# A change to a kernel

A Trainium2 kernel in raw Bass. Each change is traced through the code before it is run; then its result is given, and at the end why.

## The inputs

From the reference program:

~~~python
D_MODEL = 2048
BATCH = 1
SEQ = 256
DEPTH = 2
GRID_W = 64
A_HEAD_DIM = 128
A_WIDTH = D_MODEL // 2
A_HEADS = A_WIDTH // A_HEAD_DIM
HGRN_CHUNK = 64
B_WIDTH = D_MODEL // 2
B_GROUP_DIM = 128
B_GROUPS = B_WIDTH // B_GROUP_DIM
B_CHUNK = 128
IN0_COLS = 5 * A_WIDTH + 2 * B_WIDTH
MIX0_WIDTH = A_WIDTH + B_WIDTH
C_HEAD_DIM = 128
C_Q_HEADS = D_MODEL // C_HEAD_DIM
C_KV_HEADS = C_Q_HEADS // 4
C_GROUP = C_Q_HEADS // C_KV_HEADS
C_Q_BLOCK = 128
ROPE_THETA = 10000.0
IN1_COLS = (C_Q_HEADS + 2 * C_KV_HEADS) * C_HEAD_DIM
MIX1_WIDTH = C_Q_HEADS * C_HEAD_DIM
D_FF = 5632
CONV_W = 3
N_EVEN = (DEPTH + 1) // 2
N_ODD = DEPTH // 2
ALPHA = (2.0 * DEPTH) ** 0.25
BETA = (8.0 * DEPTH) ** -0.25
LN_EPS = 1e-5
RMS_EPS = 1e-6
DEPTH_2 = 1
D_RNN = 2048
RNN_BLOCKS = 16
RNN_BLOCK_W = D_RNN // RNN_BLOCKS
CONV_W_2 = 4
LRU_C = 8.0
HEAD_DIM = 128
HEADS_PER_GROUP = 8
DILATED_GROUPS = ((128, 1), (512, 4), (2048, 16))
N_GROUPS = len(DILATED_GROUPS)
ATTN_BLOCK = 128
def setup_inputs(seed=0):
    out = dict(first_inputs(seed))
    for name, value in second_inputs(seed + 1).items():
        if name != "x":
            out[name + "_2"] = value
    return out
def setup_inputs(seed=0):
    import zlib
    import numpy as np
    out = dict(_drawn_inputs(seed))
    spreads = {}
    factors = {'hgrn_lb_table': 4.589,
     'hgrn_norm_g': 8.0,
     'gmlp_ln_g': 8.0,
     'gmlp_ln_b': 8.0,
     'gmlp_bias': 8.0,
     'q_norm_g': 8.0,
     'k_norm_g': 8.0,
     'ffn_conv_b': 3.836,
     'b_rg_2': 8.0,
     'b_ig_2': 8.0,
     'ln_post_g_2': 3.938}
    for name, (base, spread) in spreads.items():
        noise = np.random.default_rng([zlib.crc32(name.encode()), seed]).standard_normal(out[name].shape)
        drawn = base * np.exp(spread * noise) if base else spread * noise
        out[name] = __import__('jax').numpy.asarray(drawn.astype(out[name].dtype))
    for name, factor in factors.items():
        out[name] = (out[name] * factor).astype(out[name].dtype)
    return out
~~~

## The kernel

This version passes the check below. Parts that the changes do not touch are left out, as marked.

~~~python
import math
from contextlib import ExitStack
import numpy as np
import concourse.bass as bass
from concourse import mybir
from concourse.alu_op_type import AluOpType as ALU
F32 = mybir.dt.float32
F32R = mybir.dt.float32r
I32 = mybir.dt.int32
ACT = mybir.ActivationFunctionType
AX = mybir.AxisListType.X
P = 128
T = 256
DM = 2048
MT = DM // P
# ... lines 16 to 18 left out
HT = 1024 // P
# ... lines 20 to 24 left out
SEG = 64
NSEG = T // SEG
# ... lines 27 to 43 left out
PIECES = [(0, 1), (1, 1)] + [(k, 2) for k in range(2, MT, 2)]
# ... lines 45 to 56 left out
PARS = [("hgrn_lb_table", 3 * HT), ("hgrn_norm_g", HT),
        ("qk_norm_g", (16 + 4) // 2),
        ("ffn_conv_w", 2 * 3 * 2 * FT), ("ffn_conv_b", 2 * 2 * FT),
        ("conv_w_2", 4 * MT), ("conv_b_2", MT), ("b_rg_2", MT), ("b_ig_2", MT),
        ("lru_lambda_2", MT), ("ln_pre_g_2", MT)]
# ... lines 62 to 76 left out
def program(nc, d):
    ctx = ExitStack()
    with ctx:
# ... lines 80 to 91 left out
        X0 = at[0]
        xhl = place("x_hi_lo", [P, MT, 2 * T], F32R)
# ... lines 94 to 105 left out
        nrg = place("rnn_cols", [P, 4 * MT])
# ... lines 107 to 111 left out
        def over(start, pieces):
            out, o = [], start
            for shape in pieces:
                names[0] += 1
                out.append(place(f"over{names[0]}", shape, F32, o))
                o += (4 * int(np.prod(shape[1:])) + 31) // 32 * 32
            return out, o
        acc = ctx.enter_context(nc.psum_tensor("acc", [P, 8, 2 * T], F32))
        (gpad, vpad, gconv, vconv), end = over(W0, [[P, 4, T + 2], [P, 4, T + 2], [P, 4, T], [P, 4, T]])
        assert end <= W0 + WSIZE
        (_, etmp), end = over(W0, [[P, 5 * T], [P, 4, T]])
        assert end <= W0 + WSIZE
        (row_g, row_b), end = over(W0, [[P, DM], [P, DM]])
        assert end <= W0 + WSIZE
# ... lines 126 to 130 left out
        (u_tok,), end = over(U0 + 4 * 64 * T, [[P, 2, DM]])
        assert end <= U0 + 4 * 80 * T
        (pre_squares,), _ = over(U0, [[P, 2, DM]])
        (last_squares,), _ = over(U0 + 4 * 32 * T, [[P, 2, DM]])
        (y_tok,), _ = over(U0 + 4 * 48 * T, [[P, 2, DM]])
        (post_row,), _ = over(U0 + 4 * 80 * T, [[P, DM]])
# ... lines 137 to 179 left out
        def cast_chunk(act, n):
# ... lines 181 to 183 left out
            act.activation(whi[:, n % NHI, :], raw[:, n % NRAW, :], ACT.Copy).then_inc(weights_hi, 1)
# ... lines 185 to 191 left out
        def cast_halves(act, n):
            for h, landed, done in ((0, half_landed[n], half_hi), (1, raw_landed[n], weights_hi)):
                src, hi, _ = half_of(n, h)
                act.wait_ge(landed, 16)
                act.activation(hi, src, ACT.Copy).then_inc(done, 1)
        def split_halves(dve, n):
            for h, landed, done in ((0, half_hi, half_split), (1, weights_hi, weights_split)):
                src, hi, lo = half_of(n, h)
                dve.wait_ge(landed, n + 1)
                dve.tensor_tensor(lo, src, hi.bitcast(F32), ALU.subtract).then_inc(done, 1)
# ... lines 202 to 221 left out
        def multiply(pe, name, moving, ready=None, extra=None, banks_read=None, before_k=None, by_token=()):
            per, nch = 2, NCHUNK_OF[name]
            low_first = bool(before_k)
            for i in range(NTASK[name] // 2):
                for t in range(per):
# ... lines 227 to 230 left out
                    for c in range(nch):
# ... lines 232 to 242 left out
                        first = before_k and (i, t) == (0, 0)
                        for part, places in enumerate(parts_of(n, first, c)):
                            kks = sorted({kk for _f, kk in places})
                            for low in (low_first, not low_first):
                                if first:
# ... lines 248 to 251 left out
                                elif first and c == part == 0 and not low:
# ... lines 253 to 264 left out
        def parts_of(n, first, c):
            if n < 2:
                return [[(f, kk) for kk in range(CK) for f in (2 * h, 2 * h + 1)] for h in range(2)]
            cuts = ((0, 1, 2, CK) if c == 0 else (0, 2, CK)) if first else (0, CK)
# ... lines 269 to 332 left out
        def read_out(dst, bank):
            return nc.vector.tensor_reduce(dst, halves(bank), AX, ALU.add)
# ... lines 335 to 351 left out
        def hi_part(act, q, src, dst=None):
            dst = xhl[:, 4 * q:4 * q + 4, :] if dst is None else dst
            nc.scalar.activation(dst[:, :, 0:T], src, ACT.Copy).then_inc(x_hi, 1)
# ... lines 355 to 361 left out
        def affine(dve, b, at0, n):
# ... lines 363 to 365 left out
            return dve.scalar_tensor_tensor(zp, zp, rst[:, b:b + 1], row_b[:, at0:at0 + n], ALU.mult, ALU.add)
        def group_cols(g):
            return GROUPS[g][0] * P, GROUPS[g][1] * P
        def group_affine(dve, nxt, g, b):
# ... lines 370 to 372 left out
            else:
# ... lines 374 to 377 left out
                o = dve.tensor_tensor(zp, zp, row_b[:, at0:at0 + n], ALU.add)
# ... lines 379 to 398 left out
        def dve_store_attn(i, t, task, n):
            dve, first = nc.vector, ATTN_TILE[2 * i + t]
            dve.wait_ge(chunk_used, n + 1)
            if (i, t) in V_TASK:
                for b in range(2):
                    o = dve.tensor_copy(flat(tiles(first + 2 * b, 2)), acc[:, 4 * t + b, :])
            else:
                for f in range(CF):
                    o = read_out(u[:, first + f, :], 4 * t + f)
            o.then_inc(acc_free, 1)
        def dve_store_half(hf):
            by_feature = dve_store(dil_tile(0, 0) if hf == 0 else None)
            def after(i, t, task, n):
# ... lines 412 to 416 left out
                first = dil_tile(hf, 2 * i + t)
                if (i, t) in V_BY_TOKEN:
                    for b in range(2):
                        o = dve.tensor_copy(flat(tiles(first + 2 * b, 2)), acc[:, 4 * t + b, :])
                else:
                    for f in range(CF):
                        o = read_out(u[:, first + f, :], 4 * t + f)
                o.then_inc(acc_free, 1)
            return after
        def dve_residual(name):
            occ = FEEDS[name][1]
            def after(i, t, task, n):
# ... lines 429 to 432 left out
                for b in range(2):
                    zp = part(b, 512 * q, 512)
                    wait_block(dve, name, q, b, n)
                    o = dve.scalar_tensor_tensor(zp, zp, ALPHA, acc[:, bank0 + b, :], ALU.mult, ALU.add)
# ... lines 437 to 471 left out
        def piece_hi(act, nxt, j):
# ... lines 473 to 478 left out
            else:
                o = act.activation(xhl[:, k:k + n, 0:T], piece_ps(j), ACT.Copy)
# ... lines 481 to 503 left out
        def norm_dve(dve, name):
            nxt = FEEDS[name][0]
            if name == "down1":
                dve.wait_ge(squares, 8)
                dve.tensor_reduce(moments[:, :, 0], parts[:], AX, ALU.add).then_inc(ln_var, 1)
# ... lines 509 to 528 left out
        def norm_act(act, name):
# ... lines 530 to 537 left out
            else:
                cast_chunk(act, CHUNK0[nxt])
                for b in range(2):
# ... lines 541 to 543 left out
                    for q in range(4):
                        act.wait_ge(z_norm, 4 * b + q + 1)
                        act.activation(pre_squares[:, b, 512 * q:512 * q + 512], part(b, 512 * q, 512), ACT.Square,
# ... lines 547 to 621 left out
        def conv(layer, pad, out, i, val, tiles):
# ... lines 623 to 625 left out
            def c(first, f):
                return par[:, bass.ds(first + i * 4 + f, 1)]
            for f in tiles:
                dve.tensor_scalar(out[:, f, :], pad[:, f, 1:T + 1], c(w0 + 2 * FT, f), c(b0, f),
                                  ALU.mult, ALU.add)
            for j in (0, 2):
                dve.drain()
                for f in tiles:
                    o = dve.scalar_tensor_tensor(out[:, f, :], pad[:, f, j:j + T], c(w0 + j * 2 * FT, f),
                                                 out[:, f, :], ALU.mult, ALU.add)
# ... lines 636 to 647 left out
                    if c == 1:
                        nc.vector.drain()
                        nc.vector.wait_ge(hid_ready, layer * FG + i + 1)
                    o = conv(layer, gpad, gconv, i, 0, tiles)
                    if c == 2:
                        o.then_inc(gate_conv, 1)
                elif not isinstance(i, int) or i > 0:
                    value(i - 1, c, tiles)
            def value(i, c, tiles):
                if c == 1:
                    nc.vector.drain()
                o = conv(layer, vpad, vconv, i, 1, tiles)
                if c == 2:
                    o.then_inc(val_conv, 1)
            return between, value
        def act_silu(layer):
            def after(i, t, task, n):
                if t == 1:
                    nc.scalar.wait_ge(gate_conv, layer * FG + i + 1)
                    nc.scalar.activation(gconv[:], gconv[:], ACT.Silu).then_inc(gate_silu, 1)
            return after
        def pool_hidden(layer):
            pool = nc.gpsimd
            for i in loop(pool, FG):
                pool.wait_ge(gate_silu, layer * FG + i + 1)
                pool.wait_ge(val_conv, layer * FG + i + 1)
                pool.tensor_tensor(vconv[:], vconv[:], gconv[:], ALU.mult)
                pool.drain()
                pool.tensor_copy(hid[:, bass.ds(i * 4, 4), 0:T], vconv[:])
                pool.drain()
                pool.tensor_tensor(hid[:, bass.ds(i * 4, 4), T:2 * T], vconv[:],
                                   hid[:, bass.ds(i * 4, 4), 0:T].bitcast(F32), ALU.subtract)\
                    .then_inc(hid_ready, 1)
        def hid_from(layer):
            def ready(pe, c):
                pe.wait_ge(hid_ready, layer * FG + c + 2)
            return ready
        F0, V0, I0, UU0, Q0, G0, K0, L0 = 0, 2 * HT, 3 * HT, 4 * HT, 5 * HT, 6 * HT, 7 * HT, 9 * HT
# ... lines 686 to 692 stand in the diff
        (state, decay), end = over(W0, [[P, 2, 4 * 3, P], [P, 2 * HT, NSEG]])
        assert end <= W0 + 4 * 13 * T
        (_, seg1, fwm), end = over(W0, [[P, 2 * T + 3 * T + 8 * T], [P, T], [P, 4, P]])
        assert end <= W0 + WSIZE
        (_, gm_bias, gm_ws), _ = over(W0, [[P, 5 * T], [P, HT * P], [P, HT, P]])
        (gm_row_g, gm_row_b), end = over(U0 + 4 * Q0 * T, [[P, HT * P], [P, HT * P]])
        assert end <= U0 + 4 * G0 * T
        IN_BY_TOKEN = ((2, 0), (2, 1), (3, 0), (3, 1))
        def v_block(b):
            return u[:, V0 + 4 * b:V0 + 4 * b + 4, :].rearrange("p a n -> p (a n)")
        def i_block(b):
# ... lines 704 to 711 stand in the diff
        def flat(x):
            return x.rearrange("p a n -> p (a n)")
        def utile(first, n, i):
            return u[:, bass.ds(i * n + first, n), :]
        def tiles(first, n=4):
            return u[:, first:first + n, :]
        def segs(t3):
            return t3.rearrange("p a (s c) -> p (a s) c", c=SEG)
        def seg_point(t3, point):
            n = t3.shape[1] * NSEG
            return segs(t3)[:, :, point:point + 1].to_broadcast([P, n, SEG])
        POINTS = ((SEG // 2 - 1, SEG - 1), (SEG // 2, 0))
        def hgrn_in_act(i, t, c):
            act, task, b0 = nc.scalar, 2 * i + t, 4 * (1 - t)
            j = task - 1
            if c == 3 and task == 0:
                act.wait_ge(par_landed, 16)
                act.wait_ge(lb_max, 1)
                act.activation(lbs[:, HT:4 * HT], lbs[:, HT:4 * HT], ACT.Exp).then_inc(lb_exp, 1)
            if c == 1 and 0 <= j < 4:
                act.wait_ge(acc_free, j + 3)
                act.activation(tiles(F0 + 4 * j), tiles(F0 + 4 * j), ACT.Sigmoid).then_inc(hg["sig"], 1)
            if c == 1 and task == 2:
                for dst, row in ((gm_row_g, "gmlp_ln_g"), (gm_row_b, "gmlp_ln_b")):
                    act.dma_start(dst[:], d[row].partition_broadcast(P)).then_inc(gm["rows"], 16)
            if c == 2 and task == 6:
                act.wait_ge(gm["var"], 1)
                act.activation(std, moments[:, :, 1], ACT.Sqrt, bias=eps[:, 0:1]).then_inc(gm["std"], 1)
            if c == 2 and 0 <= task - 3 < 4:
                k = task - 3
                act.wait_ge(hg["ktok_ps"], k + 1)
                for b in range(2):
                    o = act.activation(flat(tiles(L0 + 4 * k + 2 * b, 2)), acc[:, b0 + b, :], ACT.Copy)
                o.then_inc(hg["ktok"], 1)
            if c == 3 and 0 <= j < 4:
                act.wait_ge(hg["key"], j + 1)
                act.activation(tiles(F0 + 4 * j), tiles(F0 + 4 * j), ACT.Ln).then_inc(hg["log"], 1)
            if c == 3 and 0 <= task - 2 < 4:
# ... lines 750 to 753 left out
            if c == 1 and task == 3:
                act.dma_start(flat(bwm[:]), d["con"][:, CON0["bw_mask"]:CON0["bw_mask"] + 4 * P])\
                   .then_inc(hg["masks"], 16)
# ... lines 757 to 760 left out
            if c in (2, 3) and task == 13:
                act.wait_ge(gm["done"], 1)
                hgrn_exps(act, c - 2)
            if c == 1 and GT0 <= j < GT0 + 2:
                act.wait_ge(acc_free, j + 3)
                act.activation(tiles(4 * j), tiles(4 * j), ACT.Silu).then_inc(hg["silu"], 1)
        def hgrn_in_dve(i, t, c):
# ... lines 768 to 780 left out
            if c == 1 and task == 1:
                row = lambda r: lbs[:, r * HT:(r + 1) * HT]
                dve.wait_ge(lb_exp, 1)
                dve.tensor_tensor(row(0), row(1), row(2), ALU.add)
                dve.drain()
                dve.tensor_tensor(row(0), row(0), row(3), ALU.add)
# ... lines 787 to 791 left out
                dve.tensor_scalar(row(1), row(0), -1.0, 1.0, ALU.mult, ALU.add)
                dve.drain()
            if c == 1 and 0 <= k < 4:
# ... lines 795 to 798 left out
                for m in range(4 * k, 4 * k + 4):
                    dve.tensor_tensor_scan(u[:, F0 + m, way], seg1[:], u[:, F0 + m, way], 0.0, ALU.mult, ALU.add)
# ... lines 801 to 803 left out
            if c == 2 and 0 <= j < 4:
                dve.wait_ge(hg["sig"], j + 1)
                for m in range(4 * j, 4 * j + 4):
                    h = m % HT
                    o = dve.tensor_scalar(u[:, F0 + m, :], u[:, F0 + m, :], lbs[:, HT + h:HT + h + 1],
                                          lbs[:, h:h + 1], ALU.mult, ALU.add)
# ... lines 810 to 821 left out
            if c in (2, 3) and task == 6:
# ... lines 823 to 831 left out
                o = dve.scalar_tensor_tensor(vb, vb, rst[:, b:b + 1], gm_row_b[:], ALU.mult, ALU.add)
                if b:
                    o.then_inc(gm["norm"], 1)
            if c in (1, 2) and task == 11:
                if c == 1:
                    dve.wait_ge(gm["con"], 32)
                    dve.wait_ge(gm["out_ps"], 1)
                banks = range(2 * c - 2, 2 * c)
                for b in banks:
                    gated = acc[:, b0 + b, :].rearrange("p (m n t) -> p m n t", m=2, n=2)
                    bias = gm_bias[:, 2 * b * P:2 * (b + 1) * P].rearrange("p (m t) -> p m t", m=2)
                    dve.tensor_tensor(gated, gated, bias.unsqueeze(2).to_broadcast([P, 2, 2, P]), ALU.add)
                dve.drain()
                for b in banks:
                    o = dve.tensor_tensor(flat(tiles(UU0 + 2 * b, 2)), flat(tiles(UU0 + 2 * b, 2)),
                                          acc[:, b0 + b, :], ALU.mult)
                if c == 2:
                    o.then_inc(gm["done"], 1)
# ... lines 850 to 859 left out
        def dve_store_in(i, t, task, n):
            dve, x = nc.vector, t
            if (i, t) not in IN_BY_TOKEN:
                dve.wait_ge(chunk_used, n + 1)
                for f in range(CF):
                    o = read_out(u[:, 4 * task + f, :], 4 * t + f)
                    if task == 13 and f == 1:
                        o.then_inc(hg["emptied"], 1)
# ... lines 868 to 870 left out
            block = v_block if i == 2 else i_block
# ... lines 872 to 878 left out
        def hgrn_in_pool(pool):
            for task in range(1, 6):
                j, k = task - 1, task - 2
                if j < 4:
                    pool.wait_ge(hg["gate"], j + 1)
                    pool.tensor_scalar(tiles(K0 + 4 * j), tiles(F0 + 4 * j), -1.0, 1.0, ALU.mult, ALU.add)\
# ... lines 885 to 887 left out
                    pool.wait_ge(hg["exp"], k + 1)
                    pool.tensor_tensor(tiles(L0 + 4 * k), tiles(L0 + 4 * k), tiles(K0 + 4 * k), ALU.mult)\
                        .then_inc(hg["klast"], 1)
                    pool.drain()
                    pool.tensor_tensor(tiles(K0 + 4 * k), tiles(K0 + 4 * k), etmp[:], ALU.mult)\
                        .then_inc(hg["kmid"], 1)
        def hgrn_in_pe(i, t, c):
            pe, task, b0 = nc.tensor, 2 * i + t, 4 * (1 - t)
            k = task - 3
            if c == 2 and 0 <= k < 4:
                pe.wait_ge(acc_free, task + 2)
                if k == 0:
                    pe.wait_ge(con_landed, 48)
                pe.wait_ge(hg["klast"], k + 1)
                for f in range(4):
                    for b in range(2):
                        x = 2 * f + b
                        o = pe.transpose(acc[:, b0 + x // 4, (x % 4) * P:(x % 4 + 1) * P],
                                         u[:, L0 + 4 * k + f, b * P:(b + 1) * P], ident[:])
                o.then_inc(hg["ktok_ps"], 1)
            if c == 1 and task == 11:
                pe.wait_ge(acc_free, task + 2)
                pe.wait_ge(gm["con"], 32)
                pe.wait_ge(gm["norm"], 1)
                for m in range(HT):
                    for n in range(2):
                        dst = acc[:, b0 + m // 2, (m % 2) * T + n * P:(m % 2) * T + (n + 1) * P]
                        o = pe.matmul(dst, v_block(n)[:, m * P:(m + 1) * P], gm_ws[:, m, :], start=True, stop=True)
                o.then_inc(gm["out_ps"], 1)
            if c == 1 and task == 13:
                pe.wait_ge(acc_free, task + 2)
                hgrn_kv(pe, 0)
        def hgrn_in_read(i, t):
            pe, task = nc.tensor, 2 * i + t
            if 0 <= task - 4 < 4:
                pe.wait_ge(hg["ktok"], task - 3)
            if task == 12:
                pe.wait_ge(gm["done"], 1)
# ... lines 926 to 934 stand in the diff
            act.wait_ge(hg["qdiff"], g + 1)
            act.activation(qmid[:, g % 2], qmid[:, g % 2], ACT.Exp).then_inc(hg["qexp"], 1)
            for dr, last in enumerate((SEG - 1, 0)):
                f = tiles(ftile(g, 2 * dr), 2)
                act.activation(decay[:, ftile(g, 2 * dr):ftile(g, 2 * dr) + 2, :], f[:, :, last:T:SEG], ACT.Exp)
            act.drain()
            for dr in range(2):
# ... lines 942 to 956 stand in the diff
            rn = osq.rearrange("p (b a) n -> p b (a n)", b=4)
            act.activation(rn, acc[:, 4:8, :], ACT.Ln, bias=eps[:, 1:2], scale=1.0 / P)
            act.drain()
            for b in range(2):
                act.activation(osq[:, 4 * b:4 * b + 4, :], osq[:, 4 * b:4 * b + 4, :], ACT.Exp, scale=-0.5)\
                   .then_inc(hg["rn"], 1)
            act.wait_ge(hg["done"], 1)
            hi_part(act, 0, tiles(Q0))
        def hgrn_qdiff(dve, g):
            for dr in range(2):
                f = tiles(ftile(g, 2 * dr), 2)
                o = dve.tensor_tensor(segs(qmid[:, g % 2, 2 * dr:2 * dr + 2, :]), segs(f),
                                      seg_point(f, POINTS[dr][0]), ALU.subtract)
            o.then_inc(hg["qdiff"], 1)
        def hgrn_qmid(dve, g):
            s, q = g % 2, tiles(Q0 + 2 * g, 2)
            dve.wait_ge(hg["qexp"], g + 1)
            for dr in range(2):
                o = dve.tensor_tensor(qmid[:, s, 2 * dr:2 * dr + 2, :], qmid[:, s, 2 * dr:2 * dr + 2, :], q, ALU.mult)
            o.then_inc(hg["qmid"], 1)
# ... lines 977 to 984 stand in the diff
                    if j == 0:
                        o = dve.tensor_copy(st(j), kv)
                    else:
                        o = dve.scalar_tensor_tensor(st(j), st(j - 1), decay[:, ftile(g, a), sg:sg + 1], kv,
                                                     ALU.mult, ALU.add)
                if j < 2:
                    dve.drain()
            o.then_inc(hg["state"], 1)
# ... lines 993 to 1001 stand in the diff
            hgrn_prob(dve, 0)
            for g in range(1, NG):
                hgrn_states(dve, g)
                if g + 1 < NG:
                    dve.wait_ge(hg["score_ps"], g)
                    hgrn_qdiff(dve, g + 1)
# ... lines 1008 to 1018 stand in the diff
                dve.wait_ge(hg["rn"], b + 1)
                for h in range(4 * b, 4 * b + 4):
                    dve.scalar_tensor_tensor(u[:, Q0 + h, :], u[:, Q0 + h, :], pcol("hgrn_norm_g", h), osq[:, h, :],
                                             ALU.mult, ALU.mult)
                dve.drain()
                dve.wait_ge(hg["silu"], 2)
# ... lines 1025 to 1037 stand in the diff
                    f = tiles(ftile(g, 2 * dr), 2)
                    o = pool.tensor_tensor(f, f, tiles(Q0 + 2 * g, 2), ALU.mult)
                o.then_inc(hg["qcum"], 1)
        def hgrn_kv(pe, g):
            for a in range(4):
                for j in range(3):
                    sg = j if a < 2 else NSEG - 1 - j
                    rows, b = slice(SEG * (sg % 2), SEG * (sg % 2) + SEG), sg // 2
                    o = pe.matmul(kv_place(a, sg), u[rows, L0 + ftile(g, a), b * P:(b + 1) * P],
                                  i_block(b)[rows, (2 * g + a % 2) * P:(2 * g + a % 2 + 1) * P], start=True, stop=True)
            o.then_inc(hg["kv_ps"], 1)
        def hgrn_scores(pe, g):
            pe.wait_ge(hg["qmid"], g + 1)
            for a in range(4):
                for b in range(2):
                    i = 2 * a + b
                    o = pe.matmul(acc[:, 4 + i // 4, (i % 4) * P:(i % 4 + 1) * P],
                                  u[:, K0 + ftile(g, a), b * P:(b + 1) * P],
                                  qmid[:, g % 2, a, b * P:(b + 1) * P], start=True, stop=True)
            o.then_inc(hg["score_ps"], 1)
        def hgrn_values(pe, g):
            pe.wait_ge(hg["qcum"], g + 1)
            if g >= 2:
# ... lines 1061 to 1071 stand in the diff
                                      state[:, g % 2, 3 * a + j, :],
                                      u[:, ftile(g, a), sg * SEG:(sg + 1) * SEG], start=False,
                                      stop=(a >= 2 and j == 2))
            o.then_inc(hg["out_ps"], 1)
        def hgrn_pe(pe):
            pe.wait_ge(hg["state"], 1)
            hgrn_kv(pe, 1)
            pe.wait_ge(hg["emptied"], 1)
            hgrn_scores(pe, 0)
            pe.wait_ge(acc_free, TASK0["mix0_out"] + 2)
            for g in range(NG):
                if g + 1 < NG:
# ... lines 1084 to 1094 stand in the diff
                o = nc.tensor.matmul(acc[:, 4 + b, :], ones[:], flat(osq[:, 2 * b:2 * b + 2, :]), start=True, stop=True)
            o.then_inc(hg["ms_ps"], 1)
        def hgrn_read(i, t):
            if (i, t) == (0, 1):
                nc.tensor.wait_ge(hg["rn"], 1)
        (r_sq, r_rn, r_g, r_cos, r_rot, cos1, sin1), end = over(
            U0 + 4 * 24 * T, [[P, 4, T]] * 5 + [[P, T], [P, T]])
        r_lo = place("square_lo", [P, 4, T], F32R, U0 + 4 * 24 * T)
        r_hi = place("square_hi", [P, 4, T], F32R, end)
        ones_r = place("ones_r", [P, P], F32R, end + 4 * 4 * T)
        end += 4 * 4 * T + 4 * P
        (p_row, p_tok, mx, rs), end = over(
            end, [[P, 2, 4, T], [P, 4, 2 * T], [P, 2, 4], [P, 2, 4]])
        assert end <= W0 - 4 * 8 * T
        first_hl = place("attn_hi_lo", [P, 4, 2 * T], F32R, W0 - 4 * 8 * T)
        at_ = {n: sem("at_" + n) for n in (
            "con", "sq", "sq_lo", "ms_ps", "log", "rn", "g", "swap", "cos", "rot", "turned", "score_ps", "max",
            "exp", "prob", "ptok_ps", "ptok", "out_ps", "hi", "lo")}
        NUNIT = 8
        SCALE = float(P) ** -0.5
        NTURN = 5
        def heads(first, j):
            return u[:, bass.ds(j * 4 + first, 4), :]
        def since(i, t, lo, hi):
            j = 2 * i + t - 1 if isinstance(i, int) else i * 2 + (t - 1)
            return j if not isinstance(i, int) or lo <= j < hi else None
        def heads(first, j):
            return u[:, bass.ds(j * 4 + first, 4), :]
        def since(i, t, lo, hi):
            j = 2 * i + t - 1 if isinstance(i, int) else i * 2 + (t - 1)
            return j if not isinstance(i, int) or lo <= j < hi else None
        def flat(x):
            return x.rearrange("p a n -> p (a n)")
        ATTN_TILE = (16, 0, 20, 4, 8, 12)
        TURN_TASK = (0, 1, 3, 4, 5)
        TURN_IN = {1: 0, 2: 1, 4: 2, 5: 3}
        UNIT_IN = {3: 0, 4: 1, 5: 2}
        V_TASK = ((1, 0),)
        SCORE_BANK = (2, 6, 2, 0, 6, 0, 6, 0)
        OUT_BANK = (4, 0, 4, 0, 6, 0, 6, 0)
        AO = CHUNK0["attn_out"]
# ... lines 1136 to 1139 left out
        def v_attn(g, sb):
            return flat(tiles(ATTN_TILE[2] + 2 * sb, 2))[:, g * P:(g + 1) * P]
        def turn_square(act, j):
            act.wait_ge(acc_free, TASK0["attn_in"] + turn_task(j) + 3)
            if j == 0:
                act.activation(ones_r[:], ones[:], ACT.Copy)
            o = act.activation(r_sq[:], turn_four(j), ACT.Square)
            if j < 4:
                act.drain()
                o = act.activation(r_hi[:], r_sq[:], ACT.Copy)
            o.then_inc(at_["sq"], 1)
        def turn_square_lo(dve, j):
            dve.wait_ge(at_["sq"], j + 1)
# ... lines 1153 to 1161 left out
        def turn_log(act, j, bank):
            act.wait_ge(at_["ms_ps"], j + 1)
            act.activation(r_rn[:].rearrange("p (b a) n -> p b (a n)", b=2), acc[:, bank:bank + 2, :],
                           ACT.Ln, bias=eps[:, 1:2], scale=1.0 / P).then_inc(at_["log"], 1)
        def turn_rn(act):
            act.drain()
            act.activation(r_rn[:], r_rn[:], ACT.Exp, scale=-0.5).then_inc(at_["rn"], 1)
# ... lines 1169 to 1172 left out
        def turn_rope(dve, j):
# ... lines 1174 to 1180 left out
            dve.tensor_tensor(four, four, r_cos[:], ALU.add)
            dve.drain()
            dve.wait_ge(at_["rn"], j + 1)
            dve.tensor_tensor(four, four, r_rn[:], ALU.mult).then_inc(at_["turned"], 1)
        def turn_sums(pe, j, bank):
            if j < 4:
                pe.wait_ge(at_["sq_lo"], j + 1)
            else:
                pe.wait_ge(at_["sq"], j + 1)
            parts_of_sum = ((ones_r, r_hi), (ones_r, r_lo)) if j < 4 else ((ones, r_sq),)
            for at, (one, src) in enumerate(parts_of_sum):
                for h in range(2):
                    o = pe.matmul(acc[:, bank + h, :], one[:], flat(src[:, 2 * h:2 * h + 2, :]),
                                  start=(at == 0), stop=(at == len(parts_of_sum) - 1))
            o.then_inc(at_["ms_ps"], 1)
        def attn_scores(pe, n):
# ... lines 1197 to 1201 left out
            o.then_inc(at_["score_ps"], 1)
# ... lines 1203 to 1211 left out
        def attn_max(dve, n):
# ... lines 1213 to 1216 left out
            dve.wait_ge(at_["score_ps"], n + 1)
# ... lines 1218 to 1220 left out
        def attn_prob(dve, n):
# ... lines 1222 to 1225 left out
            dve.tensor_tensor(p_row[:, s], p_row[:, s], rs[:, s, :].unsqueeze(2).to_broadcast([P, 4, T]),
                              ALU.mult).then_inc(at_["prob"], 1)
        def attn_turn(pe, n):
            pe.wait_ge(at_["prob"], n + 1)
# ... lines 1230 to 1234 left out
        def attn_copy(act, n):
            act.wait_ge(at_["ptok_ps"], n + 1)
            if n >= 2:
                act.wait_ge(at_["out_ps"], n - 1)
            for h in range(2):
                o = act.activation(p_tok[:, 2 * (n % 2) + h, :], acc[:, SCORE_BANK[n] + h, :], ACT.Copy)
# ... lines 1241 to 1250 left out
        def attn_values(pe, m):
# ... lines 1252 to 1256 left out
            o.then_inc(at_["out_ps"], 1)
        def attn_hi(act, m):
            act.wait_ge(at_["out_ps"], m + 1)
            act.activation(out_pair(m)[:, :, 0:T], acc[:, OUT_BANK[m], :].rearrange("p (h n) -> p h n", h=2),
                           ACT.Copy).then_inc(x_hi if m % 2 else at_["hi"], 1)
# ... lines 1262 to 1331 left out
        def out_chunk(pe, k):
# ... lines 1333 to 1335 left out
            first, second = [(b, kk) for kk in (0, 1) for b in range(2)], [(b, kk) for kk in (2, 3) for b in range(2)]
            if c == 3:
                second = [(b, kk) for b in range(2) for kk in (2, 3)]
            for at, places in enumerate((first, second)):
                if t == 0:
                    unit_out(pe, 2 * c + at)
                for b, kk in places:
# ... lines 1343 to 1347 left out
                    last = pe.matmul(acc[:, bank + b, :], x_lo_b, w_hi, start=False, stop=(x == MT - 1))
                    if x == MT - 1 and b == 0:
# ... lines 1350 to 1422 left out
        UX0, UG0, XC0, R0, IG0 = 0, MT, 2 * MT, 3 * MT, 4 * MT
        (w_gates,), end = over(W0, [[P, 2, MT, P]])
        assert end <= W0 + WSIZE
        ru = {n: sem("ru_" + n) for n in ("con", "abs", "e", "cols", "conv", "ps", "sig", "tanh", "bsq",
                                          "sqrt", "silu", "done")}
        NSP, TMP = 0, MT
        def rnn_act(i, t, c):
            act, task = nc.scalar, 2 * i + t
            if c == 1 and task == 0:
                act.wait_ge(ru["abs"], 1)
                act.activation(nrg[:, TMP:TMP + MT], nrg[:, TMP:TMP + MT], ACT.Exp, scale=-1.0).then_inc(ru["e"], 1)
# ... lines 1434 to 1461 left out
            if c == 2 and 0 <= q < 4:
                act.wait_ge(acc_free, TASK0["rnn_in"] + 4 + q + 3)
                gq = u[:, UG0 + 4 * q:UG0 + 4 * q + 4, :]
                act.activation(gq, gq, ACT.Silu).then_inc(ru["silu"], 1)
        def rnn_cols(dve, half):
            c = lambda at0: nrg[:, at0:at0 + MT]
            lam = par[:, PAR0["lru_lambda_2"]:PAR0["lru_lambda_2"] + MT]
            sq, ser = c(2 * MT), c(3 * MT)
            if half == 0:
                dve.wait_ge(ru["e"], 1)
                dve.tensor_scalar(c(NSP), c(TMP), 2.0, None, ALU.add)
# ... lines 1473 to 1477 left out
                dve.tensor_tensor(sq, c(TMP), c(TMP), ALU.mult)
                dve.memset(ser, 1.0 / 19)
                dve.drain()
            for k in ((8, 7, 6, 5) if half == 0 else (4, 3, 2, 1, 0)):
                dve.tensor_tensor(ser, ser, sq, ALU.mult)
                dve.drain()
                dve.tensor_scalar(ser, ser, 1.0 / (2 * k + 1), None, ALU.add)
# ... lines 1485 to 1488 left out
            dve.tensor_scalar(sq, lam, -1.0, 0.0, ALU.mult, ALU.max)
            dve.drain()
            dve.tensor_tensor(c(TMP), c(TMP), sq, ALU.add)
            dve.drain()
            dve.tensor_scalar(c(NSP), c(TMP), -LRU_C, None, ALU.mult).then_inc(ru["cols"], 1)
        def rnn_dve(i, t, c):
            dve, task = nc.vector, 2 * i + t
            four = lambda at0, q: u[:, at0 + 4 * q:at0 + 4 * q + 4, :]
            if c == 1 and task == 0:
                lam = par[:, PAR0["lru_lambda_2"]:PAR0["lru_lambda_2"] + MT]
                dve.scalar_tensor_tensor(nrg[:, TMP:TMP + MT], lam, -1.0, lam, ALU.mult, ALU.max)\
# ... lines 1500 to 1503 left out
            if c in (1, 2) and 0 <= q < 4:
# ... lines 1505 to 1507 left out
                for m in ms:
                    o = dve.tensor_scalar(u[:, XC0 + m, :], u[:, UX0 + m, :], par[:, cw + 3 * MT + m:cw + 3 * MT + m + 1],
                                          pcol("conv_b_2", m), ALU.mult, ALU.add)
                for s in (1, 2, 3):
                    dve.drain()
                    for m in ms:
                        w = cw + (3 - s) * MT + m
                        o = dve.scalar_tensor_tensor(u[:, XC0 + m, s:T], u[:, UX0 + m, 0:T - s], par[:, w:w + 1],
                                                     u[:, XC0 + m, s:T], ALU.mult, ALU.add)
# ... lines 1517 to 1519 left out
            if c == 3 and 0 <= q < 4:
# ... lines 1521 to 1526 left out
                dve.scalar_tensor_tensor(xq, xq, 1.0, four(R0, q), ALU.add, ALU.mult).then_inc(ru["bsq"], 1)
            q = 2 * (task - 5) + c - 1
            if task in (5, 6) and c in (1, 2):
# ... lines 1530 to 1532 left out
                for m in range(4 * q, 4 * q + 4):
                    dve.tensor_tensor_scan(u[:, R0 + m, :], u[:, UX0 + m, :], u[:, IG0 + m, :], 0.0, ALU.mult, ALU.add)
            for q in {6: (0, 1), 7: (2,), 8: (3,)}.get(task, ()):
                if c == 3:
                    dve.drain()
                    dve.wait_ge(ru["silu"], q + 1)
                    dve.tensor_tensor(four(UX0, q), four(R0, q), four(UG0, q), ALU.mult).then_inc(ru["done"], 1)
# ... lines 1540 to 1555 left out
        OD, D0 = MT, 24
        V_BY_TOKEN = ((3, 0), (3, 1), (4, 0))
        (cos2, sin2, mask0, mask1, t_cos, t_rot, dt0), end = over(
            W0, [[P, T], [P, T], [P, 3 * P], [P, 3 * T], [P, 4, T], [P, 4, T], [P, 3, P]])
        assert end <= W0 + WSIZE
        (dp0, dp1, dt1), end = over(U0 + 4 * 80 * T, [[P, 3 * P], [P, 3 * T], [P, 6, P]])
        assert end <= W0
# ... lines 1563 to 1571 left out
        def v_tokens(hf, g, b, m):
            v0 = dil_tile(hf, 6 + g) + 2 * b
            return flat(u[:, v0:v0 + 2, :])[:, m * P:(m + 1) * P]
        def gate_tiles(hf):
            return tiles(dil_tile(hf, 9))
        dl = {n: sem("dl_" + n) for n in ("con", "swap", "cos", "turned", "score_ps", "max", "exp", "prob",
                                          "ptok_ps", "ptok", "out_ps", "out", "silu", "gated")}
        DIL_DURING = ("half1", "gates")
        def dil_act(hf, i, t, c):
# ... lines 1581 to 1586 left out
            if c == 3 and w < 4:
                bank = 4 * (1 - t)
                act.wait_ge(dl["ptok_ps"], n + 1)
                if n:
                    act.wait_ge(dl["out_ps"], n)
                act.activation(flat(dt0[:]), acc[:, bank, 0:3 * P], ACT.Copy)
                act.activation(flat(dt1[:])[:, 0:4 * P], acc[:, bank + 1, :], ACT.Copy)
                act.activation(flat(dt1[:])[:, 4 * P:6 * P], acc[:, bank + 2, 0:2 * P], ACT.Copy)\
                   .then_inc(dl["ptok"], 1)
            if c == 1 and w == 4:
                act.activation(gate_tiles(hf), gate_tiles(hf), ACT.Silu).then_inc(dl["silu"], 1)
        def dil_dve(hf, i, t, c):
            dve, w, bank = nc.vector, 2 * i + t, 4 * (1 - t)
            n = 4 * hf + w
            if c == 1 and 1 <= w <= 4:
                dve.wait_ge(dl["out_ps"], n)
                dve.tensor_copy(u[:, OD + n - 1, :], acc[:, bank + 3, 0:T]).then_inc(dl["out"], 1)
            if c == 1 and w < 4:
                dve.wait_ge(dl["score_ps"], n + 1)
                if n:
                    dve.wait_ge(dl["ptok_ps"], n)
                dve.scalar_tensor_tensor(dp0[:], acc[:, bank, 0:3 * P], SCALE, mask0[:], ALU.mult, ALU.add)
                dve.scalar_tensor_tensor(dp1[:, 0:2 * T], acc[:, bank + 1, :], SCALE, mask1[:, 0:2 * T],
                                         ALU.mult, ALU.add)
                dve.scalar_tensor_tensor(dp1[:, 2 * T:3 * T], acc[:, bank + 2, 0:T], SCALE, mask1[:, 2 * T:3 * T],
                                         ALU.mult, ALU.add)
# ... lines 1613 to 1621 left out
                dve.tensor_scalar(dp1[:], dp1[:], drs[:, 1:2], None, ALU.mult).then_inc(dl["prob"], 1)
            if c == 2 and w == 4:
                dve.wait_ge(dl["silu"], hf + 1)
# ... lines 1625 to 1627 left out
        def dil_pe(hf):
            def extra(i, t, c):
                pe, w, bank = nc.tensor, 2 * i + t, 4 * (1 - t)
                n = 4 * hf + w
                if c == 1 and w <= 4:
                    pe.wait_ge(acc_free, TASK0[DIL_DURING[hf]] + w + 2)
                    if w:
# ... lines 1635 to 1641 left out
                        o.then_inc(dl["out_ps"], 1)
                if c == 1 and w < 4:
# ... lines 1644 to 1650 left out
                    o.then_inc(dl["score_ps"], 1)
                if c == 3 and w < 4:
                    pe.wait_ge(dl["prob"], n + 1)
# ... lines 1654 to 1701 left out
        def turn_dve(hf):
            def between(i, t, c):
# ... lines 1704 to 1711 left out
                dve.tensor_tensor(turn_tiles(hf, j), t_rot[0:ROT], t_cos[0:ROT], ALU.add)\
# ... lines 1713 to 1716 left out
        DX, GR, GA = 12, 3 * MT, 4 * MT
        def four_hidden(first):
            return hid[:, first:first + 4, :]
# ... lines 1720 to 1742 left out
        (gate_rnn, gate_attn), end = over(U0 + 4 * GR * T, [[P, 2, DM], [P, 2, DM]])
        assert end <= U0 + 4 * 80 * T
# ... lines 1745 to 1753 left out
        def dve_gated(which):
            def after(i, t, task, n):
# ... lines 1756 to 1762 left out
                if which:
                    dve.drain()
                    for b in range(2):
                        o = dve.tensor_tensor(own[:, b, cols], own[:, b, cols], gate_attn[:, b, cols], ALU.add)
# ... lines 1767 to 1809 left out
        def act_last(i, t, task, n):
            act, q = nc.scalar, 2 * i + t
            for b in range(2):
                wait_block(act, "last_out", q, b, n)
                act.activation(last_squares[:, b, 512 * q:512 * q + 512], acc[:, 4 * t + b, :], ACT.Square,
# ... lines 1815 to 1820 left out
        def dve_last(i, t, task, n):
# ... lines 1822 to 1824 left out
            for b in range(2):
                dve.wait_ge(squares, 8 + 2 * q + b + 1)
                if q == 3:
                    dve.tensor_reduce(moments[:, b, 0:1], parts[:, b, :], AX, ALU.add).then_inc(ln_var, 1)
# ... lines 1829 to 1833 left out
                else:
                    dve_rstd(dve, 10 + b, b)
                    for at0 in range(0, DM, 512):
                        zp = part(b, at0, 512)
                        dve.scalar_tensor_tensor(zp, y_tok[:, b, at0:at0 + 512], rst[:, b:b + 1], zp,
                                                 ALU.mult, ALU.add).then_inc(out_ready, 1)
        FIRST_TILE = {"mix0_in": 0, "attn_in": 0, "rnn_in": 0, "half0": D0, "half1": D0 - 16}
        @block.sync
        def _(sp):
# ... lines 1843 to 1851 left out
            for dst, cn, n in ((ident[:], "ident", P), (seg1[:], "seg_start", T), (flat(fwm[:]), "fw_mask", 4 * P)):
# ... lines 1853 to 1874 left out
        def _(act):
# ... lines 1876 to 1882 left out
            for name in on:
                if name in FEEDS:
                    tail = tail_act(name)
                    def tail_between(i, t, c):
                        if name == "mix0_out" and (i, t, c) == (0, 0, 1):
                            act.wait_ge(hg["done"], 2)
                            hi_part(act, 1, tiles(Q0 + 4))
# ... lines 1890 to 1926 left out
        def _(dve):
# ... lines 1928 to 1937 left out
            for name in on:
                if name in FEEDS:
                    def residual_between(i, t, c):
# ... lines 1941 to 1943 left out
                        if name == "mix0_out" and (i, t, c) == (0, 0, 1):
                            lo_part(dve, 1, tiles(Q0 + 4), READY0[name] + 4)
# ... lines 1946 to 1984 left out
        def _(pe):
            pe.wait_ge(acc_free, 1)
            keep_clock(pe, 17)
            for name in on:
# ... lines 1989 to 1996 left out
                elif name == "mix0_out":
                    multiply_by_token(pe, name, lambda k, a, b: xhl[:, (k + HT) % MT, a:b], ready_from(name),
# ... lines 1999 to 2023 left out
def constants():
# ... lines 2025 to 2040 left out
    first = p % half < n2
    rope("rope1", np.where(first, -1.0, 1.0), pos * inv[p % n2][:, None], np.ones(P, bool))
# ... lines 2043 to 2045 left out
    first = p < rot // 2
    rope("rope2", np.where(first, -1.0, 1.0), t[None, :].astype(np.float32) * inv[p % (rot // 2)][:, None], p < rot)
    def mask(queries, keys):
        gap = queries[:, None] - keys[None, :]
        return [np.where((gap >= 0) & (gap <= w) & (gap % dil == 0), 0.0, -1e30) for w, dil in WINDOWS]
    put("dil_mask0", np.concatenate(mask(p, p), 1))
    put("dil_mask1", np.concatenate(mask(p + P, t), 1))
# ... lines 2053 to 2060 left out
def kernel(**inputs):
# ... lines 2062 to 2068 left out
    def half(h):
        queries_keys = [first + 2 * g + h for first in (8, 14) for g in range(3)]
        values = tasks_by_row(a["w_in_2"][0])[[20 + 2 * g + h for g in range(3)]]
        return [win2[queries_keys], values, win2[[26 + h]]]
    first = [2, 3, 4, 5, 12, 13, 6, 7, 10, 11, 0, 1, 8, 9]
    w_in_ab, w_in_ab_rows = tasks(a["w_in_ab"][0]), tasks_by_row(a["w_in_ab"][0])
    parts = [w_in_ab[first[:4]], w_in_ab_rows[first[4:8]], w_in_ab[first[8:]], tasks_by_row(np.roll(a["w_out_ab"][0], -HT * P, 0)), tasks(a["ffn_up"][0], pairs), tasks_by_row(a["ffn_down"][0]),
# ... lines 2076 to 2080 left out
    def by_feature(x):
        return np.ascontiguousarray(x.reshape(T, MT, P).transpose(2, 1, 0))
# ... lines 2083 to 2106 left out
~~~

## The check

Each version is built for the chip and then run in the instruction-level simulator with its race detector on. The run must end, and the outputs must be finite and agree with the reference within bounds. A version can fail by a data race, a semaphore race, a deadlock, NaN or inf, wrong values, a read of memory that it has not written, or a refusal by the build. The simulator fills memory that was never written with NaN and refuses most reads of bytes that still belong to an earlier tile. The race detector takes semaphore waits and drains, with what follows from them, as order. Queue order serves between TensorE's matmuls and transposes, except in the row-tile case below; on another engine it does not order a compute instruction's write after an earlier compute instruction's read, whatever the distance. It also counts as data races, when nothing orders them, two engines on one PSUM bank and 32-partition quadrant, reads included; two matmuls from different row tiles of one tiling mode into one bank and quadrant; and two Pool instructions in which different Q7 cores both read or both write the same 16 partitions, the cores being counted from each operand's start partition. A wait on an engine's compute instruction covers its earlier compute instructions. Most reads of SBUF or PSUM bytes last written under another tensor's name are refused, padding included.

## Change 1, to the kernel above

~~~diff
--- before.py
+++ after.py
@@ -686,7 +686,7 @@
         VT0, IT0, QT0, GT0 = V0 // 4, I0 // 4, Q0 // 4, G0 // 4
         (_, osq), end = over(X0, [[P, HT * T], [P, HT, T]])
         assert end <= X0 + 4 * HT * 2 * T
-        (prob, bwm), end = over(X0 + 4 * MT * 2 * T, [[P, 2, 8, P], [P, 4, P]])
+        (masked, prob, bwm), end = over(X0 + 4 * MT * 2 * T, [[P, 8, P], [P, 2, 4, P], [P, 4, P]])
         assert end <= U0
         (qmid,), end = over(U0 + 4 * V0 * T, [[P, 2, 4, T]])
         assert end <= U0 + 4 * I0 * T
@@ -704,8 +704,8 @@
             return u[:, I0 + 4 * b:I0 + 4 * b + 4, :].rearrange("p a n -> p (a n)")
         hg = {n: sem("hg_" + n) for n in (
             "sig", "gate", "key", "log", "diff", "exp", "klast", "kmid", "ktok_ps", "ktok",
-            "silu", "masks", "zeroed", "qdiff", "qexp", "qmid", "cumexp", "qcum", "kv_ps", "state", "score_ps", "prob",
-            "out_ps", "out", "sq", "ms_ps", "rn", "done", "emptied")}
+            "silu", "masks", "zeroed", "qdiff", "qexp", "qmid", "cumexp", "qcum", "kv_ps", "first_state", "state", "score_ps",
+            "scores_read", "prob", "out_ps", "out", "sq", "ms_ps", "rn", "done", "emptied")}
         gm = {n: sem("gm_" + n) for n in ("rows", "var", "std", "norm", "con", "out_ps", "done")}
         def pcol(name, off=0):
             return par[:, PAR0[name] + off:PAR0[name] + off + 1]
@@ -926,9 +926,11 @@
         NG = HT // 2
         kv_order = [[(a, sg) for a in range(4) for sg in ((0, 1, 2) if a < 2 else (3, 2, 1)) if sg % 2 == odd]
                     for odd in range(2)]
+        acc_flat = acc.rearrange("p a n -> p (a n)")
+        def kv_at(a, sg):
+            return 2 * T * 2 * (sg % 2) + kv_order[sg % 2].index((a, sg)) * P
         def kv_place(a, sg):
-            i = kv_order[sg % 2].index((a, sg))
-            return acc[:, 2 * (sg % 2) + i // 4, (i % 4) * P:(i % 4 + 1) * P]
+            return acc_flat[:, kv_at(a, sg):kv_at(a, sg) + P]
         def ftile(g, a):
             return HT * (a // 2) + 2 * g + a % 2
         def hgrn_exps(act, g):
@@ -942,15 +944,30 @@
                 f = tiles(ftile(g, 2 * dr), 2)
                 o = act.activation(f, f, ACT.Exp)
             o.then_inc(hg["cumexp"], 1)
+        def hgrn_first_state(act, g):
+            act.wait_ge(hg["kv_ps"], g + 1)
+            for dr in range(2):
+                first = dr * (NSEG - 1)
+                place0, place1 = (kv_at(a, first) for a in (2 * dr, 2 * dr + 1))
+                kv = acc_flat[:, place0:place1 + P].rearrange("p (x n) -> p x n", n=P)[:, 0:3:2, :]
+                o = act.activation(state[:, g % 2, 6 * dr:6 * dr + 4:3, :], kv, ACT.Copy)
+            o.then_inc(hg["first_state"], 1)
+        def hgrn_take(act, g):
+            act.wait_ge(hg["qcum"], g + 1)
+            act.wait_ge(hg["out_ps"], g + 1)
+            act.activation(flat(osq[:, 2 * g:2 * g + 2, :]), acc[:, 6 + g % 2, :], ACT.Square).then_inc(hg["sq"], 1)
+            act.activation(flat(tiles(Q0 + 2 * g, 2)), acc[:, 6 + g % 2, :], ACT.Copy).then_inc(hg["out"], 1)
         def hgrn_act(act):
             act.wait_ge(chunk_used, CHUNK0["mix0_out"])
+            hgrn_first_state(act, 1)
             hi_part(act, 2, tiles(UU0))
             for g in range(2, NG):
                 hgrn_exps(act, g)
+                hgrn_take(act, g - 2)
+                hgrn_first_state(act, g)
             hgrn_in_act(7, 0, 1)
-            for b in range(4):
-                act.wait_ge(hg["out"], b + 1)
-                act.activation(osq[:, 2 * b:2 * b + 2, :], tiles(Q0 + 2 * b, 2), ACT.Square).then_inc(hg["sq"], 1)
+            for g in range(NG - 2, NG):
+                hgrn_take(act, g)
             act.dma_start(z[:], d["x_tok"]).then_inc(z_landed, 16)
             hi_part(act, 3, tiles(UU0 + 4))
             act.wait_ge(hg["ms_ps"], 1)
@@ -977,8 +994,11 @@
         def hgrn_states(dve, g):
             s = g % 2
             dve.wait_ge(hg["cumexp"], g + 1)
-            dve.wait_ge(hg["kv_ps"], g + 1)
-            for j in range(3):
+            if g:
+                dve.wait_ge(hg["first_state"], g)
+            else:
+                dve.wait_ge(hg["kv_ps"], 1)
+            for j in range(0 if g == 0 else 1, 3):
                 for a in range(4):
                     sg = j if a < 2 else NSEG - 1 - j
                     kv, st = kv_place(a, sg), lambda j: state[:, s, 3 * a + j, :]
@@ -993,9 +1013,11 @@
         def hgrn_prob(dve, g):
             dve.wait_ge(hg["score_ps"], g + 1)
             for dr, mask in enumerate((fwm, bwm)):
-                o = dve.copy_predicated(prob[:, g % 2, 4 * dr:4 * dr + 4, :], mask[:].bitcast(I32),
+                o = dve.copy_predicated(masked[:, 4 * dr:4 * dr + 4, :], mask[:].bitcast(I32),
                                         acc[:, 4 + dr, :].rearrange("p (a n) -> p a n", a=4))
-            o.then_inc(hg["prob"], 1)
+            o.then_inc(hg["scores_read"], 1)
+            dve.drain()
+            dve.tensor_tensor(prob[:, g % 2], masked[:, 0:4, :], masked[:, 4:8, :], ALU.add).then_inc(hg["prob"], 1)
         def hgrn_dve(dve):
             dve.wait_ge(hg["masks"], 16)
             dve.wait_ge(hg["zeroed"], 1)
@@ -1008,11 +1030,9 @@
                 hgrn_prob(dve, g)
                 if g + 1 < NG:
                     hgrn_qmid(dve, g + 1)
-                hgrn_take(dve, g - 1)
                 if g == 1:
                     lo_part(dve, 2, tiles(UU0), READY0["mix0_out"] + 1)
             split_chunk(dve, CHUNK0["mix0_out"] + 1)
-            hgrn_take(dve, NG - 1)
             lo_part(dve, 3, tiles(UU0 + 4), READY0["mix0_out"] + 2)
             split_chunk(dve, CHUNK0["mix0_out"] + 2)
             for b in range(2):
@@ -1025,13 +1045,9 @@
                 dve.tensor_tensor(tiles(Q0 + 4 * b), tiles(Q0 + 4 * b), tiles(G0 + 4 * b), ALU.mult)\
                    .then_inc(hg["done"], 1)
             lo_part(dve, 0, tiles(Q0), READY0["mix0_out"] + 3)
-        def hgrn_take(dve, g):
-            dve.wait_ge(hg["qcum"], g + 1)
-            dve.wait_ge(hg["out_ps"], g + 1)
-            dve.tensor_copy(flat(tiles(Q0 + 2 * g, 2)), acc[:, 6 + g % 2, :]).then_inc(hg["out"], 1)
         def hgrn_pool(pool):
             hgrn_in_pool(pool)
-            pool.memset(prob[:], 0.0).then_inc(hg["zeroed"], 1)
+            pool.memset(masked[:], 0.0).then_inc(hg["zeroed"], 1)
             for g in range(NG):
                 pool.wait_ge(hg["cumexp"], g + 1)
                 for dr in range(2):
@@ -1061,11 +1077,11 @@
                 pe.wait_ge(hg["out"], g - 1)
             for hh in range(2):
                 o0, bank = hh * T, 6 + g % 2
+                for b in range(2):
+                    pe.matmul(acc[:, bank, o0 + b * P:o0 + (b + 1) * P],
+                              i_block(b)[:, (2 * g + hh) * P:(2 * g + hh + 1) * P],
+                              prob[:, g % 2, 2 * hh + b, :], start=(b == 0), stop=False)
                 for a in (hh, 2 + hh):
-                    for b in range(2):
-                        pe.matmul(acc[:, bank, o0 + b * P:o0 + (b + 1) * P],
-                                  i_block(b)[:, (2 * g + hh) * P:(2 * g + hh + 1) * P],
-                                  prob[:, g % 2, 2 * a + b, :], start=(a < 2 and b == 0), stop=False)
                     for j in range(3):
                         sg = j + 1 if a < 2 else NSEG - 2 - j
                         o = pe.matmul(acc[:, bank, o0 + sg * SEG:o0 + (sg + 1) * SEG],
@@ -1084,11 +1100,11 @@
                     if g:
                         pe.wait_ge(hg["state"], g + 1)
                         hgrn_kv(pe, g + 1)
-                    pe.wait_ge(hg["prob"], g + 1)
+                    pe.wait_ge(hg["scores_read"], g + 1)
                     hgrn_scores(pe, g + 1)
                 else:
                     pe.wait_ge(hg["state"], g + 1)
-                    pe.wait_ge(hg["prob"], g + 1)
+                pe.wait_ge(hg["prob"], g + 1)
                 hgrn_values(pe, g)
             for b in range(4):
                 pe.wait_ge(hg["sq"], b + 1)
~~~

### Trace

1. The diff, hunk by hunk.
 - Hunk 1: `prob` [P,2,8,P] becomes `masked` [P,8,P] plus `prob` [P,2,4,P]; `bwm` follows.
 - Hunk 2: new semaphores `first_state` and `scores_read`.
 - Hunk 3: `acc_flat`, `kv_at` and a flat `kv_place` over banks 0-3.
 - Hunk 4: ACT gains `hgrn_first_state` (reads banks 0, 2 and 3, writes `state`) and `hgrn_take` (reads bank 6 + g%2, writes `osq` and the Q tiles, increments `sq` then `out`); `hgrn_act` is reordered.
 - Hunk 5: DVE `hgrn_states` skips j=0 for g>0 and waits `first_state`.
 - Hunk 6: `hgrn_prob` goes through `masked`, increments `scores_read`, drains, adds into `prob`.
 - Hunks 7-8: DVE `hgrn_take` is removed; Pool zeroes `masked`.
 - Hunk 9: half as many prob matmuls in `hgrn_values`.
 - Hunk 10: PE waits `scores_read` before scores and `prob` before values.

2. Space and names. Old: 2*8*128*4 = 8192 bytes, then `bwm`. New: 4096 + 4096 bytes, then `bwm` at the same offset. `masked` is fully zeroed by Pool before `zeroed`, for which DVE waits; `prob` is written whole by the add before PE reads it. This closes.

3. Does the flat placement match the old? `kv_order[0]` is (0,0),(0,2),(1,0),(1,2),(2,2),(3,2); `kv_order[1]` is (0,1),(1,1),(2,3),(2,1),(3,3),(3,1). The base is 1024*(sg%2) columns plus 128*i, which is bank 2*(sg%2)+i//4, slot i%4, as before. In `hgrn_first_state`, dr=0 has places 0 and 256, so the slice is 0:384 and blocks 0 and 2 are picked. For dr=1 the places are 1024+256=1280 and 1024+512=1536; 1280:1664 gives blocks 0 and 2, one in bank 2 and one in bank 3. The output `6*dr:6*dr+4:3` is 0,3 and 6,9, which equals 3*a. The values are right. The Trainium skill's advanced page allows one instruction to read several PSUM banks.

4. Does the new ACT write of `state` race with readers? `hgrn_first_state(1)` waits `kv_ps` 2, and kv(1) follows `state` 1. For g=2 it comes after `hgrn_take(act, 0)`, which waits `out_ps` 1, so values(0) has finished with slot 0. For g=3, `out_ps` 2 covers slot 1. DVE states(g) waits `first_state` g; the increments come at g=1,2,3, giving 1,2,3. Its later writes and kv reads inherit the order. kv(g+1) waits `state` g+1, which follows the ACT read of kv(g). This closes, bank sharing in 0-3 included.

5. Is there a cycle? ACT g=2: exps(2) needs qdiff(2), from DVE g=1 after states(1), which needs `first_state` 1, already issued. take(0) needs values(0): `prob` 1 and `qcum` 1. first_state(2) needs kv(2), which needs `state` 2. DVE states(2) then needs `first_state` 2 and `cumexp` 3, both from ACT without a return dependence. ACT g=3 repeats it: qdiff(3) follows states(2); take(1) needs values(1); first_state(3) needs kv(3) after `state` 3. PE values(2) needs `out` 1 and values(3) needs `out` 2, given by take(0) and take(1). No cycle appears in the printed waits.

6. `masked` reuse on DVE: prob(g) reads it in the add, and prob(g+1) overwrites it. Between them states(g+1) runs `if j < 2: dve.drain()` at j=1, so a drain intervenes. The copy-to-add read is covered by the new drain. `prob` slot g%2 was read by values(g-2); states(g) waited `first_state` g, which follows take(g-2) and so `out_ps` g-1. For the score banks, PE waits `scores_read` g+1, raised by the second masked copy, which covers the first. Closed.

7. `hgrn_values`: scores have i=2a+b, so bank 4 holds a=0,1 and bank 5 holds a=2,3. The add pairs forward and backward at 2*hh+b, the index PE reads. With `start=(b == 0)`, the first matmul of each hh clears the bank's bits. The hh=0 data is finished when hh=1 clears them, and b=1 overwrites where its bits are clear. The sum is linear, so the result agrees.

8. What happens to the bank of `hgrn_take`? Formerly DVE copied bank 6 + g%2 and raised `out`; ACT waited `out` b+1, squared the SBUF copy and raised `sq`. Thus `sq` implied that the PSUM bank had been read. Now ACT does:
 `act.activation(flat(osq[:, 2 * g:2 * g + 2, :]), acc[:, 6 + g % 2, :], ACT.Square).then_inc(hg["sq"], 1)`
 and only then
 `act.activation(flat(tiles(Q0 + 2 * g, 2)), acc[:, 6 + g % 2, :], ACT.Copy).then_inc(hg["out"], 1)`.
 `sq` g+1 therefore fires while the Copy out of the same bank is still to run.

9. Who writes those banks after `sq`? At the end of `hgrn_pe`: `for b in range(4): pe.wait_ge(hg["sq"], b + 1)`, directly followed by `o = nc.tensor.matmul(acc[:, 4 + b, :], ones[:], ...)`.
 - b=0: `sq` 1, bank 4. b=1: `sq` 2, bank 5. Their scores were read by DVE before `prob` 4. Safe.
 - b=2: `sq` 3, bank 6. take(2) reads bank 6; its Square raised `sq` to 3, and its Copy is not covered by that wait.
 - b=3: `sq` 4, bank 7. take(3)'s Square raised `sq` to 4; its Copy still reads bank 7.

10. Could another wait cover those Copies? PE's last `out` wait is in values(3), `pe.wait_ge(hg["out"], g - 1)` = 2, which covers only take(0) and take(1). The hunk ends on the `sq` wait and the next printed line is the matmul, so no unseen line lies between. `sq` 4 does cover take(2)'s Copy, but only after the b=2 matmul has been issued; nothing covers take(3)'s Copy before the b=3 write. TensorE and ScalarE thus meet on the same bytes unordered. The Trainium skill's PSUM page says such same-bank, same-quadrant pairs collide and the hardware does not arbitrate.

11. Remaining place: in values(2) and values(3), the waits `out` 1 and 2 do cover the Copy, which follows Square on ACT, so banks 6 and 7 are safe there. The ACT write of Q tiles waits `qcum`, and `out_ps` follows `qmid` through the scores. Closed.

12. Forecast: the new `kv` and `state` paths order themselves, but the final ones-matmuls overwrite banks 6 and 7 on a wait that no longer covers ACT's last read. The absence of an ordering edge holds on every schedule, so the race detector should report it; wrong values would be a consequence.

Verdict before the run: it fails with a data race (chance of passing: 4 in 100).

### Result

The version failed with a data race.

~~~text
PsumBankConflict: PSUM bank conflict (core 0): PE WRITE(acc) and the earlier Activation READ(acc) both use PSUM bank 6, partitions 0-31, and nothing orders them: the earlier instruction is Activation instruction #131 and engine PE is only synchronized with Activation instructions through #130.
Prior Instruction I-653 : ACT Activation out=[dt.float32@u_tiles_55_set+11264:[[22528, 128], [1, 512]]] in=[dt.float32@acc_set+3072:[[4096, 128], [1, 512]], 0, 1, 0] func=ActivationFunctionType.Copy  update:S[hg_out]++1
Current Instruction I-8546 :  PE Matmult wait:S[hg_sq]>=3 out=[dt.float32@acc_set+3072:[[4096, 128], [1, 512]]] in=[dt.float32@over15_78_set+1024:[[2048, 128], [1, 512]], dt.float32@ones_58_set:[[128, 128], [1, 128]]] start_tensor_calc=True stop_tensor_calc=True tile_size=(128, 128) tile_position=(0, 0) 
~~~

## Trying a fix

Steps 8 to 10 found this fault. Instruction #131 is the bank 6 `ACT.Copy` of `hgrn_take` that raises `hg["out"]`; PE's `S[hg_sq]>=3` reaches only the Square before it, #130. The repair tried here makes each final ones-matmul wait for its Copy, on bank 7 too.

~~~diff
--- before.py
+++ after.py
@@ -1109,4 +1109,5 @@
             for b in range(4):
                 pe.wait_ge(hg["sq"], b + 1)
+                pe.wait_ge(hg["out"], b + 1)
                 o = nc.tensor.matmul(acc[:, 4 + b, :], ones[:], flat(osq[:, 2 * b:2 * b + 2, :]), start=True, stop=True)
             o.then_inc(hg["ms_ps"], 1)
~~~

`out` reaches b+1 only after the Copy of take(b), so banks 6 and 7 have had their last ScalarE read before the ones-matmuls write them. ScalarE raises all four counts before it waits `ms_ps`, so no cycle arises. The remaining risk is a second fault: the `z` DMA no longer follows DVE's former `out`, hence neither `lo_part` 2 nor the first split chunk, and where `z` lies is not printed. A pass is still likely. Chance of passing: 86 in 100.

The patched version passed the check.

The pass confirms that the added `out` wait orders PE behind the Copies out of banks 6 and 7; the patched version was not run on a chip. It also clears the forecast's worry over the `z` DMA for this check. That worry was wrong about `lo_part` 2: DVE runs it at g=1, before `prob` 4, and `values(3)`, `out_ps` 4 and take(3) still put the DMA after it. Only the order after the first split chunk was lost. The patch cures the fault and keeps the whole change. It gives up only the overlap of a ones-matmul with its own Copy. The `sq` wait kept beside it is now redundant, and no other printed place needs mending.

## Why change 1 failed

The deciding rule comes from the message and from the Trainium skill's page "PSUM — Partial Sum Buffer": two engines on one bank and quadrant need an order between them. Before the change ACT waited for DVE's `out` before it squared the SBUF copy, so `sq` implied that the bank had been read. That page measured TensorE writes against ScalarE reads as an error with wrong data, so a chip is exposed too whenever the two overlap.

The trace in hindsight. The forecast before the run was right, and steps 8 to 10 decided it. The bank 7 pair of take(3) in step 9 is the same fault; the patched version removes it by waiting for `out` 4. That version keeps the `state`, `masked` and `kv_place` code, so its pass agrees with the closings of steps 2 to 7 and 11. Step 5 rested partly on left-out lines, as its "in the printed waits" says.

To carry over. When a read of a PSUM bank moves to another engine beside a second read of that bank, check that the bank's next writer is ordered after the last of the reads, not only after the first.
